# A change to a kernel

A Trainium2 kernel in raw Bass. Each change is traced through the code before it is run; then its result is given, and at the end why.

## The inputs

From the reference program:

~~~python
D_MODEL = 1024
BATCH = 1
SEQ = 1024
DEPTH = 1
CHUNK = 64
HEAD_DIM = 64
A_HEADS = 8
A_KV_HEADS = 2
A_GROUP = A_HEADS // A_KV_HEADS
WINDOW = 128
WINDOW_CHUNKS = WINDOW // CHUNK
BAND = WINDOW_CHUNKS * CHUNK
B_HEADS = 4
B_V_DIM = 2 * HEAD_DIM
Q_BLOCK = 128
A_Q = A_HEADS * HEAD_DIM
A_KV = A_KV_HEADS * HEAD_DIM
B_QK = B_HEADS * 2 * HEAD_DIM
B_V = B_HEADS * B_V_DIM
D_MIX = A_Q + B_V
D_IN = A_Q + 2 * A_KV + 2 * B_QK + B_V
SPLITS = [A_Q, A_Q + A_KV, A_Q + 2 * A_KV, A_Q + 2 * A_KV + B_QK, A_Q + 2 * A_KV + 2 * B_QK]
N_BUCKETS = 32
MAX_DISTANCE = 128
D_FF = 2816
CONV_WIDTH = 3
D_PLE = 256
NEG_INF = -1e30
EPS = 1e-6
kernel_name = 'hybrid_swa_sink_diffattn_convffn_block'
_drawn_inputs = setup_inputs
def setup_inputs(seed: int = 0) -> dict:
    key = jax.random.key(seed)
    ks = jax.random.split(key, 20)
    f32 = jnp.float32
    nrm = lambda k, shp, sc: jax.random.normal(k, shp, f32) * sc
    return {
        'x': nrm(ks[0], (BATCH, SEQ, D_MODEL), 1.0),
        'p': nrm(ks[1], (DEPTH, BATCH, SEQ, D_PLE), 1.0),
        'w_in': nrm(ks[2], (DEPTH, D_MODEL, D_IN), D_MODEL ** -0.5),
        'w_out': nrm(ks[3], (DEPTH, D_MIX, D_MODEL), D_MIX ** -0.5),
        'sinks': nrm(ks[4], (DEPTH, A_HEADS), 0.5),
        'lambda_q': nrm(ks[5], (DEPTH, 2, HEAD_DIM), 0.1),
        'lambda_k': nrm(ks[6], (DEPTH, 2, HEAD_DIM), 0.1),
        'subln_gain': 1.0 + nrm(ks[7], (DEPTH, B_V_DIM), 0.02),
        'rel_bias': nrm(ks[8], (N_BUCKETS, A_HEADS + B_HEADS), 0.5),
        'norm_mix': 1.0 + nrm(ks[9], (DEPTH, D_MODEL), 0.02),
        'norm_ffn': 1.0 + nrm(ks[10], (DEPTH, D_MODEL), 0.02),
        'norm_ple': 1.0 + nrm(ks[11], (DEPTH, D_MODEL), 0.02),
        'w_ffn_in': nrm(ks[12], (DEPTH, D_MODEL, 2 * D_FF), D_MODEL ** -0.5),
        'conv_w': nrm(ks[13], (DEPTH, CONV_WIDTH, D_FF), CONV_WIDTH ** -0.5),
        'conv_b': nrm(ks[14], (DEPTH, D_FF), 0.01),
        'w_ffn_out': nrm(ks[15], (DEPTH, D_FF, D_MODEL), D_FF ** -0.5),
        'w_ple': nrm(ks[16], (DEPTH, D_PLE, D_MODEL), D_PLE ** -0.5),
        'w_ple_gate': nrm(ks[17], (DEPTH, D_MODEL, D_MODEL), D_MODEL ** -0.5),
        'norm_final': 1.0 + nrm(ks[18], (D_MODEL,), 0.02),
    }
def setup_inputs(seed=0):
    import zlib
    import numpy as np
    out = dict(_drawn_inputs(seed))
    spreads = {}
    factors = {'sinks': 64.0,
     'subln_gain': 5.159,
     'norm_mix': 2.819,
     'norm_ffn': 4.352,
     'norm_ple': 64.0,
     'conv_b': 25.338,
     'norm_final': 8.444}
    for name, (base, spread) in spreads.items():
        noise = np.random.default_rng([zlib.crc32(name.encode()), seed]).standard_normal(out[name].shape)
        drawn = base * np.exp(spread * noise) if base else spread * noise
        out[name] = __import__('jax').numpy.asarray(drawn.astype(out[name].dtype))
    for name, factor in factors.items():
        out[name] = (out[name] * factor).astype(out[name].dtype)
    return out
~~~

## The kernel

This version passes the check below. Parts that the changes do not touch are left out, as marked.

~~~python
import math
from contextlib import ExitStack
import numpy as np
import concourse.bass as bass
from concourse import mybir
F32 = mybir.dt.float32
F32R = mybir.dt.float32r
ALU = mybir.AluOpType
ACT = mybir.ActivationFunctionType
AX = mybir.AxisListType
P = 128
D = 1024
SEQ = 1024
KD = D // P
NT = SEQ // P
CHUNK = 64
NCH = SEQ // CHUNK
HD = 64
AH, AKV, BH = 8, 2, 4
NB, MAXD = 32, 128
DFF = 2816
NF = DFF // P
DPLE = 256
KP = DPLE // P
EPS = 1e-6
LAMBDA_INIT = 0.8 - 0.6 * math.exp(-0.3 * 0)
Q_SCALE = HD ** -0.5
QA0, KA0, VA0 = 0, 512, 640
QB0, KB0, VB0 = 768, 1280, 1792
HALF = 512
REL0 = 255
NREL = 384
FAR_BUCKET = NB // 2 - 1
LOWEST = -3.0e38
NEG_INF = -1e30
SPLIT3 = ((0, 0), (0, 1), (1, 0))
def bucket_one_hot():
    rel = np.arange(NREL) - REL0
    nb = NB // 2
    n = np.abs(rel)
    exact = nb // 2
    nf = np.maximum(n, 1).astype(np.float32)
    large = exact + (np.log(nf / np.float32(exact)) / np.float32(math.log(MAXD / exact))
                     * np.float32(nb - exact)).astype(np.int32)
    large = np.minimum(large, nb - 1)
    bucket = np.where(rel > 0, nb, 0) + np.where(n < exact, n, large)
    return (bucket[None, :] == np.arange(NB)[:, None]).astype(np.float32)
def build(nc, x, p, w_in, w_out, sinks, lambda_q, lambda_k, subln_gain, rel_bias, norm_mix, norm_ffn,
# ... lines 49 to 54 left out
    def sb(stack, name, shape, dt=F32):
        return stack.enter_context(nc.sbuf_tensor(name, shape, dt))
    sems = {}
    def sem(name):
        sems[name] = ctx.enter_context(nc.semaphore(name))
        return sems[name]
    act_t = sb(ctx, "act_t", [P, 2, KD, SEQ], F32R)
    ident = sb(ctx, "ident", [P, P])
    cols = sb(ctx, "cols", [P, 4 * NF])
    stat = sb(ctx, "stat", [P, 64])
    ps = ctx.enter_context(nc.psum_tensor("ps", [P, 8, HALF], F32))
    psf = ps[:, :, :].rearrange("p b n -> p (b n)")
    k_a = sb(attn, "k_a", [P, 2, SEQ], F32R)
    v_a = sb(attn, "v_a", [P, 2 * NT, 2, P], F32R)
    w_sl = sb(attn, "w_sl", [P, 2, 2, KD, P], F32R)
    w_raw = sb(attn, "w_raw", [P, KD, P])
# ... lines 71 to 76 left out
    x_in = sb(early, "x_in", [P, 2, D])
    xs0 = sb(early, "xs0", [P, 2, D])
    g_mix = sb(early, "g_mix", [P, D])
    wv_raw = sb(early, "wv_raw", [P, 2, KD, P])
# ... lines 81 to 97 left out
    y_t = bias_a[:, 0, 0, :]
    wv_b = qk[:, :, :, :, :].rearrange("p a b c n -> p (a b c n)").rearrange("p (l k n) -> p l k n", l=2, k=KD)
    wv_a = w_sl[:, 1]
    q_a = qk[:, :, :, :, :].rearrange("p s a b n -> p (s a b n)").rearrange("p (s l c u q) -> p s l c u q",
                                                                           s=2, l=2, c=NCH, u=2)
    raw = sb(late, "raw", [P, 3, D])
    h = sb(late, "h", [P, NT, D])
    xs = sb(late, "xs", [P, 2, D])
# ... lines 106 to 109 left out
    wbuf = sb(late, "wbuf", [P, 16 * D], F32R)
    late.close()
    wo = wbuf[:, :].rearrange("p (l k n) -> p l k n", l=2, k=KD)
    wf = wbuf[:, 0:12 * D].rearrange("p (s l j n) -> p s l j n", s=2, l=2, j=3)
    ut = wbuf[:, 12 * D:16 * D].rearrange("p (s l n) -> p s l n", s=2, l=2)
    wp = wbuf[:, 0:4 * D].rearrange("p (l k n) -> p l k n", l=2, k=KP)
    pt = wbuf[:, 4 * D:5 * D].rearrange("p (s l n) -> p s l n", s=2, l=2)
    g_ple, g_fin = g_ffn, a_buf[:, 0:D]
    p_in = xs[:, 1, :].rearrange("p (s n) -> p s n", s=2)
    names = """a_stored ident_ready cols_in cols_t onehot_in brow_t brow_ready brow_out bias_in consts_in
# ... lines 120 to 122 left out
    b_scores b_max b_exp b_diff b_turned b_thi b_tlo b_pv b_part b_sum b_sq b_y b_yturned b_yhi b_ylo
     wo_hi wo_lo x_again mix_back oproj h_mid sq1 ms1 pow1 xs1_ready tr1 xhi1 xlo1 gffn_in
    rin rout f_hi f_lo f_in a_copied gelu_done conv_done u_ready u_hi u_lo f_out h_add pad_zero
     wg_hi wg_lo  gple_in sq2 ms2 pow2 xs2_ready tr2 xhi2 xlo2 gate_done pp_done
    sig_done gated h_new sq3 ms3 pow3 o_ready o_stored dve_self act_self pool_self""".split()
    for n in names:
        sem(n)
    S = type("S", (), sems)
    def ring(name, n):
        return [ctx.enter_context(nc.semaphore(f"{name}{k}")) for k in range(n)]
    x_loaded, wv_loaded, p_loaded = ring("x_loaded", 2), ring("wv_loaded", 2), ring("p_loaded", 2)
    raw_loaded = ring("raw_loaded", 3)
    b_stored = ring("b_stored", 2)
    tiles = [[(KA0, P)]]
# ... lines 137 to 142 left out
    NTILE = len(tiles)
    NUNIT = 2 * NTILE
    FIRST_UNITS = 6
    w_count = np.cumsum([16 * len(t) for t in tiles]).tolist()
    NA, NBS = 2 * NT, BH * NT
    def a_fill(n):
        return FIRST_UNITS + n // 2 if n < NA else None
    def b_fill(n):
        return FIRST_UNITS + NA // 2 + n // 2 if n < NBS - NT else None
    def e_a(n):
        return e_t[:, n % 3 // 2, n % 3 % 2, HALF:2 * HALF]
    def first_key(n, c):
        return HD if n % NT == 0 and c == 0 else 0
    def tile_dst(j, half, part):
        sl = slice(HALF * half, HALF * (half + 1))
        if j == 0:
            return k_a[:, part, sl]
        st, u = (j - 1) // 2, (j - 1) % 2
        if st < 2:
            return q_a[:, st, part, NCH // 2 * half:NCH // 2 * (half + 1), u, :]
        return qk[:, st % 2, u, part, sl]
    def unit_src(u):
        src = ps[:, unit_bank(u), :]
        return src.rearrange("p (c q) -> p c q", q=CHUNK) if 1 <= u // 2 <= 4 else src
    def is_query(j):
        return j > 0 and (j <= 4 or j % 2 == 1)
    def unit_bank(u):
        return u % 2 if u < FIRST_UNITS else 0
    w_in_v = w_in.rearrange("(k p) n -> p k n", p=P)
    w_fi = w_ffn_in.rearrange("(k p) n -> p k n", p=P)
    w_fo = w_ffn_out.rearrange("(f p) n -> f p n", p=P)
    def row(v, n):
        return bass.AP(v.tensor, v.offset, [[0, P], [1, n]])
    def bits(ap):
        return ap.bitcast(F32)
    block = ctx.enter_context(nc.Block())
    @block.sync
    def _(sp):
        sp.dma_start(x_in[:, 0, :], x[0:P, :]).then_inc(x_loaded[0], 16)
        sp.dma_start(g_mix[:, :], row(norm_mix, D)).then_inc(S.gain_in, 16)
        def load_v(r):
            if r >= 2:
                sp.wait_ge(S.wv_lo, r - 1)
            c = VB0 + P * r if r < 4 else VA0
            sp.dma_start(wv_raw[:, r % 2], w_in_v[:, :, c:c + P]).then_inc(wv_loaded[r % 2], 16)
        load_v(0)
        load_v(1)
        sp.dma_start(x_in[:, 1, :], x[P:2 * P, :]).then_inc(x_loaded[1], 16)
        sp.dma_start(prow[0:3 * NF, :], conv_w.rearrange("c (f p) -> (c f) p", p=P)).then_inc(S.cols_in, 16)
        sp.dma_start(prow[3 * NF:4 * NF, :], conv_b.rearrange("(f p) -> f p", p=P)).then_inc(S.cols_in, 16)
        sp.dma_start(oneh[:, :], onehot).then_inc(S.onehot_in, 16)
# ... lines 194 to 196 left out
            sp.dma_start(lqk[:, 2 + j], row(lambda_k[j], HD)).then_inc(S.consts_in, 16)
        sp.dma_start(sink_row[:, :], row(sinks, AH)).then_inc(S.consts_in, 16)
        sp.dma_start(farc[:, :], row(rel_bias[FAR_BUCKET, AH:AH + BH], BH)).then_inc(S.consts_in, 16)
        load_v(2)
        load_v(3)
        load_v(4)
        def load_w(j):
            if j >= 1:
                sp.wait_ge(S.w_lo, j)
            at = 0
            for c, n in tiles[j]:
                sp.dma_start(w_raw[:, :, at:at + n], w_in_v[:, :, c:c + n]).then_inc(S.w_loaded, 16)
                at += n
# ... lines 210 to 247 left out
        def mix_b_back(hh):
            for l in range(2):
                sp.dma_start(bits(act_t[:, l, 4 + hh, :]).rearrange("d (i q) -> d i q", q=P),
                             mix_b[hh * NT:(hh + 1) * NT, :, l, :].rearrange("i d q -> d i q")).then_inc(S.mix_back, 16)
# ... lines 252 to 286 left out
        def load_in(f, at):
            sp.dma_start(raw[:, 0, :].rearrange("p (k n) -> p k n", k=KD), at(w_fi, f)).then_inc(S.rin, 16)
            sp.dma_start(raw[:, 1, :].rearrange("p (k n) -> p k n", k=KD), at(w_fi, f, NF)).then_inc(S.rin, 16)
        def cols_at(w, f, skip=0):
            return w[:, :, bass.ds((f + skip) * P, P)]
# ... lines 292 to 299 left out
        def load_g(r):
            src = w_ple_gate[r * P:(r + 1) * P, :] if r < KD else w_ple[(r - KD) * P:(r - KD + 1) * P, :]
            sp.dma_start(raw[:, (KD + r) % 3, :], src).then_inc(raw_loaded[(KD + r) % 3], 16)
        for r in range(KD + KP):
            if (KD + r) % 3 == 2 and r < 3:
                sp.wait_ge(S.f_lo, NF + 1)
            if r >= 3:
                sp.wait_ge(S.wg_lo, r - 2)
            load_g(r)
        sp.wait_ge(S.xlo1, NT)
        sp.dma_start(g_ple[:, :], row(norm_ple, D)).then_inc(S.gple_in, 16)
        sp.wait_ge(S.conv_done, NF)
        sp.dma_start(g_fin, row(norm_final, D)).then_inc(S.gple_in, 16)
        for t in range(2):
            sp.dma_start(p_in[:, t, 0:DPLE], p[t * P:(t + 1) * P, :]).then_inc(p_loaded[t % 2], 16)
        for t in range(2, NT):
            sp.wait_ge(S.tr2, t - 1)
            sp.dma_start(p_in[:, t % 2, 0:DPLE], p[t * P:(t + 1) * P, :]).then_inc(p_loaded[t % 2], 16)
# ... lines 318 to 326 left out
    def _(pool):
# ... lines 328 to 332 left out
        def power(src, dst, ready, done, n):
            pool.wait_ge(ready, n + 1)
            nc.gpsimd.tensor_tensor(dst, src, stat[:, 63:64], ALU.pow).then_inc(done, 1)
# ... lines 336 to 338 left out
        def link(ins):
            chain[0] += 1
            ins.then_inc(S.pool_self, 1)
            pool.wait_ge(S.pool_self, chain[0])
# ... lines 343 to 356 left out
            nc.gpsimd.tensor_tensor(y_t[:, :], o, g_sub[:, :], ALU.mult).then_inc(S.b_y, 1)
        for t in range(NT):
            power(stat[:, t:t + 1], stat[:, 8 + t:9 + t], S.ms1, S.pow1, t)
        power(stat[:, 20:21], stat[:, 28:29], S.ms2, S.pow2, 0)
        for t in range(NT + 1):
            if t + 1 < NT:
                power(stat[:, 21 + t:22 + t], stat[:, 29 + t:30 + t], S.ms2, S.pow2, t + 1)
# ... lines 364 to 366 left out
    def _(act):
        def copy(dst, src, done, scale=1.0):
            nc.scalar.activation(dst, src, ACT.Copy, scale=scale).then_inc(done, 1)
        def square(src, junk, acc, done):
            nc.scalar.activation(junk, src, ACT.Square, accum_out=acc).then_inc(done, 1)
        def split_v(r):
            act.wait_ge(wv_loaded[r % 2], 16 * (r // 2 + 1))
            dst = wv_b[:, 0, :, P * r:P * r + P] if r < 4 else wv_a[:, 0]
            copy(dst, wv_raw[:, r % 2], S.wv_hi)
        def split_w(j):
            act.wait_ge(S.w_loaded, w_count[j])
            if j == 1:
                act.wait_ge(S.vproj, NT)
            if j >= 2:
                act.wait_ge(S.unit_done, 2 * (j - 1))
            copy(w_sl[:, j % 2, 0], w_raw[:, :, :], S.w_hi)
        for t in range(NT + 2):
            if t < NT:
                act.wait_ge(x_loaded[t % 2], 16 * (t // 2 + 1))
                if t >= 2:
                    act.wait_ge(S.tr0, t - 1)
                square(x_in[:, t % 2, :], xs0[:, t % 2, :], stat[:, 56 + t % 2:57 + t % 2], S.sq0)
            if t == 0:
                split_v(0)
                split_v(1)
                act.wait_ge(S.cols_t, 1)
                copy(cols[:, :], ps[:, 7, 0:4 * NF], S.act_self)
                act.wait_ge(S.brow_t, 1)
                copy(brow[:, :], ps[0:AH + BH, 6, 0:NREL], S.brow_ready)
            if t == 1:
                split_v(2)
                split_v(3)
                split_v(4)
            if t == 5:
                split_w(0)
# ... lines 402 to 412 left out
        def unit_hi(u):
            j, half = u // 2, u % 2
            act.wait_ge(S.unit_done, u + 1)
            copy(tile_dst(j, half, 0), unit_src(u), S.unit_hi, Q_SCALE if is_query(j) else 1.0)
# ... lines 417 to 426 left out
        def after_unit(u):
            if u % 2 == 1 and next_w[0] < NTILE:
                split_w(next_w[0])
                next_w[0] += 1
# ... lines 431 to 446 left out
        def fill_hi(u, n):
            if u is not None and n % 2 == 1:
                unit_hi(u)
                after_unit(u)
# ... lines 451 to 500 left out
                act.wait_ge(S.b_sum, m + 1)
                square(o_t[:, :], o_sb[:, 0, :], stat[:, 16 + 3 * (m % 2):17 + 3 * (m % 2)], S.b_sq)
            fill_hi(b_fill(n), n)
        act.wait_ge(S.b_ylo, NBS)
        for k in range(KD):
            act.wait_ge(raw_loaded[k % 3], 16 * (k // 3 + 1))
            copy(wo[:, 0, k, :], raw[:, k % 3, :], S.wo_hi)
        for t in range(NT + 1):
            if t < NT:
                act.wait_ge(S.h_mid, t + 1)
                if t >= 2:
                    act.wait_ge(S.tr1, t - 1)
                square(h[:, t, :], xs[:, t % 2, :], stat[:, 56 + t % 2:57 + t % 2], S.sq1)
            if t >= 1:
                act.wait_ge(S.tr1, t)
                b = 4 + 2 * ((t - 1) % 2)
                copy(act_t[:, 0, :, (t - 1) * P:t * P], ps[:, b:b + 2, :].rearrange("p b (k n) -> p (b k) n", k=4),
                     S.xhi1)
        def f_split_hi(f, s, first=False, last=False):
            if not last:
                act.wait_ge(S.rin, 32 * f + 32)
            if not first:
                act.wait_ge(S.rout, 16 * f)
            for j in range(3):
                if (first and j == 2) or (last and j < 2):
                    continue
                ins = nc.scalar.activation(wf[:, s, 0, j, :], raw[:, j, :], ACT.Copy)
            ins.then_inc(S.f_hi, 1)
        def f_act(f, s, nothing=None):
            act.wait_ge(S.f_in, f + 1)
            copy(a_buf[:, 2:2 + SEQ], ps[:, 0:2, :].rearrange("p b n -> p (b n)"), S.a_copied)
            act.wait_ge(S.conv_done, f + 1)
            nc.scalar.activation(gel[:, :], conv[:, :], ACT.Gelu).then_inc(S.gelu_done, 1)
            act.wait_ge(S.u_ready, f + 1)
            copy(ut[:, s, 0, :], conv[:, :], S.u_hi)
        act.wait_ge(S.oproj, NT)
        f_split_hi(0, 0, first=True)
        f_split_hi(1, 1)
        act.wait_ge(S.pad_zero, 1)
        f_act(0, 0)
# ... lines 541 to 545 left out
                act.wait_ge(S.f_out, 2 * NT * f)
                f_split_hi(f + 2, (1 + d) % 2)
        for f in range(NF - 3, NF):
            f_act(f, f % 2)
            if f + 2 <= NF:
                act.wait_ge(S.f_out, 2 * NT * f)
                f_split_hi(f + 2, f % 2, last=f + 2 == NF)
        for r in range(KD + KP):
            act.wait_ge(raw_loaded[(KD + r) % 3], 16 * ((KD + r) // 3 + 1))
            if r == KD:
                act.wait_ge(S.f_out, 2 * NT * NF)
            dst = act_t[:, 0, r, :] if r < KD else wp[:, 0, r - KD, :]
            copy(dst, raw[:, (KD + r) % 3, :], S.wg_hi)
        def ple_norm(t):
            act.wait_ge(S.h_add, 2 * NT * NF)
            if t >= 1:
                act.wait_ge(S.tr2, t)
            square(h[:, t, :], xs[:, 0, :], stat[:, 56 + t % 2:57 + t % 2], S.sq2)
        def ple_hi(t):
            act.wait_ge(S.tr2, t + 1)
            if t >= 2:
                act.wait_ge(S.pp_done, t - 1)
            nc.scalar.activation(ut[:, t % 2, 0, :], ps[:, 0:2, :].rearrange("p b n -> p (b n)"), ACT.Copy)
            copy(pt[:, t % 2, 0, :], ps[:, 2, 0:DPLE], S.xhi2)
        ple_norm(0)
        ple_hi(0)
        for t in range(NT + 1):
            if t >= 1:
                act.wait_ge(S.h_new, t)
                square(h[:, t - 1, :], conv[:, :], stat[:, 58 + t % 2:59 + t % 2], S.sq3)
# ... lines 576 to 585 left out
    def _(dve):
        self_n = [0]
        def link(ins):
            self_n[0] += 1
            ins.then_inc(S.dve_self, 1)
            dve.wait_ge(S.dve_self, self_n[0])
        def low(dst, src, hi, done, scale=None):
            if scale is None:
                ins = nc.vector.tensor_tensor(dst, src, hi.bitcast(F32), ALU.subtract)
            else:
                ins = nc.vector.scalar_tensor_tensor(out=dst, in0=src, scalar=scale, in1=hi.bitcast(F32),
                                                     op0=ALU.mult, op1=ALU.subtract)
            if done is not None:
                ins.then_inc(done, 1)
            return ins
        def mean_eps(src, dst, width, done):
            nc.vector.tensor_scalar(dst, src, 1.0 / width, EPS, ALU.mult, ALU.add).then_inc(done, 1)
        def split_v(r):
            dve.wait_ge(S.wv_hi, r + 1)
            dst = wv_b[:, :, :, P * r:P * r + P] if r < 4 else wv_a
            low(dst[:, 1], wv_raw[:, r % 2], dst[:, 0], S.wv_lo)
        def split_w(j):
            dve.wait_ge(S.w_hi, j + 1)
            low(w_sl[:, j % 2, 1], w_raw[:, :, :], w_sl[:, j % 2, 0], S.w_lo)
        for t in range(NT + 2):
            if t < NT:
                dve.wait_ge(S.sq0, t + 1)
                mean_eps(stat[:, 56 + t % 2:57 + t % 2], stat[:, t:t + 1], D, S.ms0)
            if t == 0:
                split_v(0)
                split_v(1)
                dve.wait_ge(S.gain_in, 16)
            if t < NT:
                dve.wait_ge(S.pow0, t + 1)
                nc.vector.scalar_tensor_tensor(out=xs0[:, t % 2, :], in0=x_in[:, t % 2, :],
                                               scalar=stat[:, 8 + t:9 + t], in1=g_mix[:, :],
                                               op0=ALU.mult, op1=ALU.mult).then_inc(S.xs0_ready, 1)
            if t == 1:
                split_v(2)
                split_v(3)
                split_v(4)
            if t == 5:
                split_w(0)
# ... lines 629 to 653 left out
        def unit_lo(u):
            j, half = u // 2, u % 2
            dve.wait_ge(S.unit_hi, u + 1)
            low(tile_dst(j, half, 1), unit_src(u), tile_dst(j, half, 0), S.unit_lo,
                Q_SCALE if is_query(j) else None)
# ... lines 659 to 666 left out
        def after_unit(u):
            if u % 2 == 1 and next_w[0] < NTILE:
                split_w(next_w[0])
                next_w[0] += 1
# ... lines 671 to 716 left out
        def fill_lo(u, n):
            if u is not None and n % 2 == 1:
                unit_lo(u)
                after_unit(u)
# ... lines 721 to 781 left out
                dve.wait_ge(S.b_thi, m + 1)
                low(a_t[:, 1, 0:w], psf[:, 5 * HALF:5 * HALF + w], a_t[:, 0, 0:w], S.b_tlo)
            fill_lo(b_fill(n), n)
        for k in range(KD):
            dve.wait_ge(S.wo_hi, k + 1)
            low(wo[:, 1, k, :], raw[:, k % 3, :], wo[:, 0, k, :], S.wo_lo)
        dve.wait_ge(S.x_again, 16 * NT)
        dve.wait_ge(S.gffn_in, 16)
        for t in range(NT + 1):
# ... lines 791 to 797 left out
                dve.wait_ge(S.pow1, t + 1)
                nc.vector.scalar_tensor_tensor(out=xs[:, t % 2, :], in0=h[:, t, :], scalar=stat[:, 8 + t:9 + t],
                                               in1=g_ffn[:, :], op0=ALU.mult, op1=ALU.mult).then_inc(S.xs1_ready, 1)
            if t >= 1:
                dve.wait_ge(S.xhi1, t)
                b = 4 + 2 * ((t - 1) % 2)
                sl = slice((t - 1) * P, t * P)
                low(act_t[:, 1, :, sl], ps[:, b:b + 2, :].rearrange("p b (k n) -> p (b k) n", k=4),
                    act_t[:, 0, :, sl], S.xlo1)
        nc.vector.memset(a_buf[:, 0:2], 0.0).then_inc(S.pad_zero, 1)
        def f_split_lo(f, s, first=False, last=False):
            dve.wait_ge(S.f_hi, f + 1)
            for j in range(3):
                if (first and j == 2) or (last and j < 2):
                    continue
                ins = low(wf[:, s, 1, j, :], raw[:, j, :], wf[:, s, 0, j, :], None)
            ins.then_inc(S.f_lo, 1)
        conv_n = self_n[0]
        def f_dve(f, s):
            dve.wait_ge(S.a_copied, f + 1)
            def tap(j):
                return cols[:, bass.ds(f + NF * j, 1)]
            nc.vector.tensor_scalar(conv[:, :], a_buf[:, 0:SEQ], tap(0), tap(3), ALU.mult, ALU.add
                                    ).then_inc(S.dve_self, 1)
            dve.wait_ge(S.dve_self, 2 * f + (conv_n + 1))
            nc.vector.scalar_tensor_tensor(out=conv[:, :], in0=a_buf[:, 1:1 + SEQ], scalar=tap(1), in1=conv[:, :],
                                           op0=ALU.mult, op1=ALU.add).then_inc(S.dve_self, 1)
            dve.wait_ge(S.dve_self, 2 * f + (conv_n + 2))
            nc.vector.scalar_tensor_tensor(out=conv[:, :], in0=a_buf[:, 2:2 + SEQ], scalar=tap(2), in1=conv[:, :],
                                           op0=ALU.mult, op1=ALU.add).then_inc(S.conv_done, 1)
            dve.wait_ge(S.gelu_done, f + 1)
            nc.vector.tensor_tensor(conv[:, :], ps[:, 2:4, :].rearrange("p b n -> p (b n)"), gel[:, :],
                                    ALU.mult).then_inc(S.u_ready, 1)
            dve.wait_ge(S.u_hi, f + 1)
            low(ut[:, s, 1, :], conv[:, :], ut[:, s, 0, :], S.u_lo)
        def f_adds(f):
            for g in range(2 * NT):
                t, half = g // 2, g % 2
                sl = slice(HALF * half, HALF * half + HALF)
                dve.wait_ge(S.f_out, 2 * NT * f + (g + 1))
                nc.vector.tensor_tensor(h[:, t, sl], ps[:, 4 + g % 4, :], h[:, t, sl], ALU.add).then_inc(S.h_add, 1)
        f_split_lo(0, 0, first=True)
        f_split_lo(1, 1)
        f_dve(0, 0)
        f_split_lo(2, 0)
# ... lines 843 to 845 left out
                f_adds(f - 1)
                f_dve(f, (1 + d) % 2)
                f_split_lo(f + 2, (1 + d) % 2)
        for f in range(NF - 3, NF):
            f_adds(f - 1)
            f_dve(f, f % 2)
            if f + 2 <= NF:
                f_split_lo(f + 2, f % 2, last=f + 2 == NF)
        for r in range(KD):
            dve.wait_ge(S.wg_hi, r + 1)
            low(act_t[:, 1, r, :], raw[:, (KD + r) % 3, :], act_t[:, 0, r, :], S.wg_lo)
        f_adds(NF - 1)
        for r in range(KD, KD + KP):
            dve.wait_ge(S.wg_hi, r + 1)
            low(wp[:, 1, r - KD, :], raw[:, (KD + r) % 3, :], wp[:, 0, r - KD, :], S.wg_lo)
        dve.wait_ge(S.gple_in, 32)
        def ple_norm(t):
            dve.wait_ge(S.sq2, t + 1)
            mean_eps(stat[:, 56 + t % 2:57 + t % 2], stat[:, 20 + t:21 + t], D, S.ms2)
            dve.wait_ge(S.pow2, t + 1)
            nc.vector.scalar_tensor_tensor(out=xs[:, 0, :], in0=h[:, t, :], scalar=stat[:, 28 + t:29 + t],
                                           in1=g_ple[:, :], op0=ALU.mult, op1=ALU.mult).then_inc(S.xs2_ready, 1)
        def ple_lo(t):
            dve.wait_ge(S.xhi2, t + 1)
            low(ut[:, t % 2, 1, :], ps[:, 0:2, :].rearrange("p b n -> p (b n)"), ut[:, t % 2, 0, :], None)
            low(pt[:, t % 2, 1, :], ps[:, 2, 0:DPLE], pt[:, t % 2, 0, :], S.xlo2)
        ple_norm(0)
        ple_lo(0)
        for t in range(NT + 1):
            if t >= 1:
                m = t - 1
                dve.wait_ge(S.sig_done, m + 1)
# ... lines 878 to 895 left out
    def _(pe):
        def mm(dst, lhs, rhs, start, stop):
            return nc.tensor.matmul(dst, lhs, rhs, start=start, stop=stop)
# ... lines 899 to 903 left out
        def turn8(src, bank, done):
            for k in range(KD):
                ins = nc.tensor.transpose(psf[:, bank * HALF + k * P:bank * HALF + (k + 1) * P],
                                          src[:, k * P:(k + 1) * P], ident[:, :])
            ins.then_inc(done, 1)
# ... lines 909 to 948 left out
        def a_out(m, g, c):
            return ps[0:HD, 6 + m % 2, 2 * P * g:2 * P * (g + 1)].rearrange("d (e c q) -> d e c q", e=2, c=2)[:, :, c, :]
# ... lines 951 to 1077 left out
        def f_in(f, s, first=False):
            pe.wait_ge(S.f_lo, f + 1)
            for j in range(2):
                if not first:
                    pe.wait_ge((S.a_copied, S.u_ready)[j], f)
                for half in range(2):
                    for k in range(KD):
                        for n, (a, b) in enumerate(SPLIT3):
                            ins = mm(ps[:, 2 * j + half, :], wf[:, s, a, j, k * P:(k + 1) * P],
                                     act_t[:, b, k, HALF * half:HALF * (half + 1)],
                                     k == 0 and n == 0, k == KD - 1 and n == 2)
            ins.then_inc(S.f_in, 1)
        def f_out(f, s, first=False):
            pe.wait_ge(S.f_lo, f + 2)
            pe.wait_ge(S.u_lo, f + 1)
            for g in range(2 * NT):
                t, half = g // 2, g % 2
                if g >= 4 or not first:
                    pe.wait_ge(S.h_add, 2 * NT * f + (g - 3))
                for n, (a, b) in enumerate(SPLIT3):
                    ins = mm(ps[:, 4 + g % 4, :], ut[:, s, a, t * P:(t + 1) * P],
                             wf[:, 1 - s, b, 2, HALF * half:HALF * (half + 1)], n == 0, n == 2)
                ins.then_inc(S.f_out, 1)
        pe.wait_ge(S.xlo1, NT)
        f_in(0, 0, first=True)
        f_in(1, 1)
        f_out(0, 0, first=True)
# ... lines 1105 to 1109 left out
        for f in range(NF - 2, NF):
            f_in(f, f % 2)
            f_out(f - 1, (f - 1) % 2)
        f_out(NF - 1, (NF - 1) % 2)
        def ple_turn(t):
            pe.wait_ge(S.xs2_ready, t + 1)
            pe.wait_ge(p_loaded[t % 2], 16 * (t // 2 + 1))
            if t >= 1:
                pe.wait_ge(S.xlo2, t)
            for k in range(KP):
                nc.tensor.transpose(ps[:, 2, k * P:(k + 1) * P], p_in[:, t % 2, k * P:(k + 1) * P], ident[:, :])
            turn8(xs[:, 0, :], 0, S.tr2)
        ple_turn(0)
        for t in range(NT):
            pe.wait_ge(S.xlo2, t + 1)
            if t == 0:
                pe.wait_ge(S.wg_lo, KD + KP)
            if t >= 1:
                pe.wait_ge(S.sig_done, t)
            for k in range(KD):
                for n, (a, b) in enumerate(SPLIT3):
                    for half in range(2):
                        ins = mm(ps[:, 3 + half, :], ut[:, t % 2, a, k * P:(k + 1) * P],
                                 act_t[:, b, k, HALF * half:HALF * (half + 1)],
                                 k == 0 and n == 0, k == KD - 1 and n == 2)
            ins.then_inc(S.gate_done, 1)
            if t + 1 < NT:
                ple_turn(t + 1)
            if t >= 1:
                pe.wait_ge(S.gated, t)
            for k in range(KP):
                for n, (a, b) in enumerate(SPLIT3):
# ... lines 1142 to 1147 left out
_INS = ['x', 'p', 'w_in', 'w_out', 'sinks', 'lambda_q', 'lambda_k', 'subln_gain', 'rel_bias', 'norm_mix',
        'norm_ffn', 'norm_ple', 'w_ffn_in', 'conv_w', 'conv_b', 'w_ffn_out', 'w_ple', 'w_ple_gate', 'norm_final']
def kernel(**inputs):
# ... lines 1151 to 1154 left out
    for name in _INS:
# ... lines 1156 to 1161 left out
        args.append(nc.dram_tensor(f"in_{name}", a.shape, F32, kind="ExternalInput").ap())
    oh = bucket_one_hot()
    arrays["in_onehot"] = oh
    args.append(nc.dram_tensor("in_onehot", oh.shape, F32, kind="ExternalInput").ap())
    args.append(nc.dram_tensor("out_0", (SEQ, D), F32, kind="ExternalOutput").ap())
    args.append(nc.dram_tensor("bias_rows", (AH + BH, P, NREL), F32).ap())
    args.append(nc.dram_tensor("mix_a", (2 * NT, HD, 2, HALF), F32).ap())
    args.append(nc.dram_tensor("mix_b", (BH * NT, P, 2, P), F32).ap())
# ... lines 1170 to 1173 left out
~~~

## The check

Each version is built for the chip and then run in the instruction-level simulator with its race detector on. The run must end, and the outputs must be finite and agree with the reference within bounds. A version can fail by a data race, a semaphore race, a deadlock, NaN or inf, wrong values, a read of memory that it has not written, or a refusal by the build. The simulator fills memory that was never written with NaN and refuses most reads of bytes that still belong to an earlier tile.

## Change 1, to the kernel above

~~~diff
--- before.py
+++ after.py
@@ -98,6 +98,9 @@
     y_t = bias_a[:, 0, 0, :]
     wv_b = qk[:, :, :, :, :].rearrange("p a b c n -> p (a b c n)").rearrange("p (l k n) -> p l k n", l=2, k=KD)
     wv_a = w_sl[:, 1]
+    raws = [wv_raw[:, 0], wv_raw[:, 1]] + [v.bitcast(F32).rearrange("p (k n) -> p k n", k=KD)
+                                           for v in (k_a[:, 0, :], k_a[:, 1, :])]
+    raws = [wv_raw[:, 0], wv_raw[:, 1], w_raw[:, :, :], x_in[:, 0, :].rearrange("p (k n) -> p k n", k=KD), xs0[:, 0, :].rearrange("p (k n) -> p k n", k=KD)]
     q_a = qk[:, :, :, :, :].rearrange("p s a b n -> p (s a b n)").rearrange("p (s l c u q) -> p s l c u q",
                                                                            s=2, l=2, c=NCH, u=2)
     raw = sb(late, "raw", [P, 3, D])
@@ -112,8 +115,8 @@
     wo = wbuf[:, :].rearrange("p (l k n) -> p l k n", l=2, k=KD)
     wf = wbuf[:, 0:12 * D].rearrange("p (s l j n) -> p s l j n", s=2, l=2, j=3)
     ut = wbuf[:, 12 * D:16 * D].rearrange("p (s l n) -> p s l n", s=2, l=2)
-    wp = wbuf[:, 0:4 * D].rearrange("p (l k n) -> p l k n", l=2, k=KP)
-    pt = wbuf[:, 4 * D:5 * D].rearrange("p (s l n) -> p s l n", s=2, l=2)
+    wp = wbuf[:, 6 * D:10 * D].rearrange("p (l k n) -> p l k n", l=2, k=KP)
+    pt = wbuf[:, 0:D].rearrange("p (s l n) -> p s l n", s=2, l=2)
     g_ple, g_fin = g_ffn, a_buf[:, 0:D]
     p_in = xs[:, 1, :].rearrange("p (s n) -> p s n", s=2)
     names = """a_stored ident_ready cols_in cols_t onehot_in brow_t brow_ready brow_out bias_in consts_in
@@ -123,14 +126,14 @@
     b_scores b_max b_exp b_diff b_turned b_thi b_tlo b_pv b_part b_sum b_sq b_y b_yturned b_yhi b_ylo
      wo_hi wo_lo x_again mix_back oproj h_mid sq1 ms1 pow1 xs1_ready tr1 xhi1 xlo1 gffn_in
     rin rout f_hi f_lo f_in a_copied gelu_done conv_done u_ready u_hi u_lo f_out h_add pad_zero
-     wg_hi wg_lo  gple_in sq2 ms2 pow2 xs2_ready tr2 xhi2 xlo2 gate_done pp_done
+     wg_hi wg_lo  gple_in gfin_in sq2 ms2 pow2 xs2_ready tr2 xhi2 xlo2 gate_done pp_done
     sig_done gated h_new sq3 ms3 pow3 o_ready o_stored dve_self act_self pool_self""".split()
     for n in names:
         sem(n)
     S = type("S", (), sems)
     def ring(name, n):
         return [ctx.enter_context(nc.semaphore(f"{name}{k}")) for k in range(n)]
-    x_loaded, wv_loaded, p_loaded = ring("x_loaded", 2), ring("wv_loaded", 2), ring("p_loaded", 2)
+    x_loaded, wv_loaded, p_loaded = ring("x_loaded", 2), ring("wv_loaded", 5), ring("p_loaded", 2)
     raw_loaded = ring("raw_loaded", 3)
     b_stored = ring("b_stored", 2)
     tiles = [[(KA0, P)]]
@@ -181,12 +184,13 @@
         sp.dma_start(x_in[:, 0, :], x[0:P, :]).then_inc(x_loaded[0], 16)
         sp.dma_start(g_mix[:, :], row(norm_mix, D)).then_inc(S.gain_in, 16)
         def load_v(r):
-            if r >= 2:
-                sp.wait_ge(S.wv_lo, r - 1)
             c = VB0 + P * r if r < 4 else VA0
-            sp.dma_start(wv_raw[:, r % 2], w_in_v[:, :, c:c + P]).then_inc(wv_loaded[r % 2], 16)
+            sp.dma_start(raws[r], w_in_v[:, :, c:c + P]).then_inc(wv_loaded[r], 16)
         load_v(0)
         load_v(1)
+        load_v(2)
+        load_v(3)
+        load_v(4)
         sp.dma_start(x_in[:, 1, :], x[P:2 * P, :]).then_inc(x_loaded[1], 16)
         sp.dma_start(prow[0:3 * NF, :], conv_w.rearrange("c (f p) -> (c f) p", p=P)).then_inc(S.cols_in, 16)
         sp.dma_start(prow[3 * NF:4 * NF, :], conv_b.rearrange("(f p) -> f p", p=P)).then_inc(S.cols_in, 16)
@@ -197,9 +201,6 @@
             sp.dma_start(lqk[:, 2 + j], row(lambda_k[j], HD)).then_inc(S.consts_in, 16)
         sp.dma_start(sink_row[:, :], row(sinks, AH)).then_inc(S.consts_in, 16)
         sp.dma_start(farc[:, :], row(rel_bias[FAR_BUCKET, AH:AH + BH], BH)).then_inc(S.consts_in, 16)
-        load_v(2)
-        load_v(3)
-        load_v(4)
         def load_w(j):
             if j >= 1:
                 sp.wait_ge(S.w_lo, j)
@@ -300,18 +301,18 @@
         def load_g(r):
             src = w_ple_gate[r * P:(r + 1) * P, :] if r < KD else w_ple[(r - KD) * P:(r - KD + 1) * P, :]
             sp.dma_start(raw[:, (KD + r) % 3, :], src).then_inc(raw_loaded[(KD + r) % 3], 16)
+        sp.wait_ge(S.xlo1, NT)
+        sp.dma_start(g_ple[:, :], row(norm_ple, D)).then_inc(S.gple_in, 16)
+        for t in range(2):
+            sp.dma_start(p_in[:, t, 0:DPLE], p[t * P:(t + 1) * P, :]).then_inc(p_loaded[t % 2], 16)
         for r in range(KD + KP):
             if (KD + r) % 3 == 2 and r < 3:
                 sp.wait_ge(S.f_lo, NF + 1)
             if r >= 3:
                 sp.wait_ge(S.wg_lo, r - 2)
             load_g(r)
-        sp.wait_ge(S.xlo1, NT)
-        sp.dma_start(g_ple[:, :], row(norm_ple, D)).then_inc(S.gple_in, 16)
         sp.wait_ge(S.conv_done, NF)
-        sp.dma_start(g_fin, row(norm_final, D)).then_inc(S.gple_in, 16)
-        for t in range(2):
-            sp.dma_start(p_in[:, t, 0:DPLE], p[t * P:(t + 1) * P, :]).then_inc(p_loaded[t % 2], 16)
+        sp.dma_start(g_fin, row(norm_final, D)).then_inc(S.gfin_in, 16)
         for t in range(2, NT):
             sp.wait_ge(S.tr2, t - 1)
             sp.dma_start(p_in[:, t % 2, 0:DPLE], p[t * P:(t + 1) * P, :]).then_inc(p_loaded[t % 2], 16)
@@ -357,7 +358,13 @@
             nc.gpsimd.tensor_tensor(y_t[:, :], o, g_sub[:, :], ALU.mult).then_inc(S.b_y, 1)
         for t in range(NT):
             power(stat[:, t:t + 1], stat[:, 8 + t:9 + t], S.ms1, S.pow1, t)
-        power(stat[:, 20:21], stat[:, 28:29], S.ms2, S.pow2, 0)
+        for r in range(KD + KP):
+            pool.wait_ge(S.wg_hi, r + 1)
+            dst = act_t[:, :, r, :] if r < KD else wp[:, :, r - KD, :]
+            nc.gpsimd.tensor_tensor(dst[:, 1], raw[:, (KD + r) % 3, :], dst[:, 0].bitcast(F32), ALU.subtract
+                                    ).then_inc(S.wg_lo, 1)
+            if r == 5:
+                power(stat[:, 20:21], stat[:, 28:29], S.ms2, S.pow2, 0)
         for t in range(NT + 1):
             if t + 1 < NT:
                 power(stat[:, 21 + t:22 + t], stat[:, 29 + t:30 + t], S.ms2, S.pow2, t + 1)
@@ -370,9 +377,9 @@
         def square(src, junk, acc, done):
             nc.scalar.activation(junk, src, ACT.Square, accum_out=acc).then_inc(done, 1)
         def split_v(r):
-            act.wait_ge(wv_loaded[r % 2], 16 * (r // 2 + 1))
+            act.wait_ge(wv_loaded[r], 16)
             dst = wv_b[:, 0, :, P * r:P * r + P] if r < 4 else wv_a[:, 0]
-            copy(dst, wv_raw[:, r % 2], S.wv_hi)
+            copy(dst, raws[r], S.wv_hi)
         def split_w(j):
             act.wait_ge(S.w_loaded, w_count[j])
             if j == 1:
@@ -501,6 +508,16 @@
                 act.wait_ge(S.b_sum, m + 1)
                 square(o_t[:, :], o_sb[:, 0, :], stat[:, 16 + 3 * (m % 2):17 + 3 * (m % 2)], S.b_sq)
             fill_hi(b_fill(n), n)
+        def f_split_hi(f, s, first=False, last=False):
+            if not last:
+                act.wait_ge(S.rin, 32 * f + 32)
+            if not first:
+                act.wait_ge(S.rout, 16 * f)
+            for j in range(3):
+                if (first and j == 2) or (last and j < 2):
+                    continue
+                ins = nc.scalar.activation(wf[:, s, 0, j, :], raw[:, j, :], ACT.Copy)
+            ins.then_inc(S.f_hi, 1)
         act.wait_ge(S.b_ylo, NBS)
         for k in range(KD):
             act.wait_ge(raw_loaded[k % 3], 16 * (k // 3 + 1))
@@ -511,30 +528,31 @@
                 if t >= 2:
                     act.wait_ge(S.tr1, t - 1)
                 square(h[:, t, :], xs[:, t % 2, :], stat[:, 56 + t % 2:57 + t % 2], S.sq1)
+            if t == NT:
+                act.wait_ge(S.oproj, NT)
+                f_split_hi(0, 0, first=True)
             if t >= 1:
                 act.wait_ge(S.tr1, t)
                 b = 4 + 2 * ((t - 1) % 2)
                 copy(act_t[:, 0, :, (t - 1) * P:t * P], ps[:, b:b + 2, :].rearrange("p b (k n) -> p (b k) n", k=4),
                      S.xhi1)
-        def f_split_hi(f, s, first=False, last=False):
-            if not last:
-                act.wait_ge(S.rin, 32 * f + 32)
-            if not first:
-                act.wait_ge(S.rout, 16 * f)
-            for j in range(3):
-                if (first and j == 2) or (last and j < 2):
-                    continue
-                ins = nc.scalar.activation(wf[:, s, 0, j, :], raw[:, j, :], ACT.Copy)
-            ins.then_inc(S.f_hi, 1)
-        def f_act(f, s, nothing=None):
+        def wg_split(r):
+            act.wait_ge(raw_loaded[(KD + r) % 3], 16 * ((KD + r) // 3 + 1))
+            if r == KD:
+                act.wait_ge(S.f_out, 2 * NT * (NF - 1))
+            dst = act_t[:, 0, r, :] if r < KD else wp[:, 0, r - KD, :]
+            copy(dst, raw[:, (KD + r) % 3, :], S.wg_hi)
+        def f_act(f, s, last=False):
             act.wait_ge(S.f_in, f + 1)
             copy(a_buf[:, 2:2 + SEQ], ps[:, 0:2, :].rearrange("p b n -> p (b n)"), S.a_copied)
+            if last:
+                wg_split(0)
+                wg_split(1)
+                wg_split(2)
             act.wait_ge(S.conv_done, f + 1)
             nc.scalar.activation(gel[:, :], conv[:, :], ACT.Gelu).then_inc(S.gelu_done, 1)
             act.wait_ge(S.u_ready, f + 1)
             copy(ut[:, s, 0, :], conv[:, :], S.u_hi)
-        act.wait_ge(S.oproj, NT)
-        f_split_hi(0, 0, first=True)
         f_split_hi(1, 1)
         act.wait_ge(S.pad_zero, 1)
         f_act(0, 0)
@@ -546,18 +564,12 @@
                 act.wait_ge(S.f_out, 2 * NT * f)
                 f_split_hi(f + 2, (1 + d) % 2)
         for f in range(NF - 3, NF):
-            f_act(f, f % 2)
+            f_act(f, f % 2, last=f == NF - 1)
             if f + 2 <= NF:
                 act.wait_ge(S.f_out, 2 * NT * f)
                 f_split_hi(f + 2, f % 2, last=f + 2 == NF)
-        for r in range(KD + KP):
-            act.wait_ge(raw_loaded[(KD + r) % 3], 16 * ((KD + r) // 3 + 1))
-            if r == KD:
-                act.wait_ge(S.f_out, 2 * NT * NF)
-            dst = act_t[:, 0, r, :] if r < KD else wp[:, 0, r - KD, :]
-            copy(dst, raw[:, (KD + r) % 3, :], S.wg_hi)
         def ple_norm(t):
-            act.wait_ge(S.h_add, 2 * NT * NF)
+            act.wait_ge(S.h_add, 2 * NT * (NF - 1) + 2 * (t + 1))
             if t >= 1:
                 act.wait_ge(S.tr2, t)
             square(h[:, t, :], xs[:, 0, :], stat[:, 56 + t % 2:57 + t % 2], S.sq2)
@@ -565,10 +577,16 @@
             act.wait_ge(S.tr2, t + 1)
             if t >= 2:
                 act.wait_ge(S.pp_done, t - 1)
+            else:
+                act.wait_ge(S.f_out, 2 * NT * (NF - 1 + t))
             nc.scalar.activation(ut[:, t % 2, 0, :], ps[:, 0:2, :].rearrange("p b n -> p (b n)"), ACT.Copy)
             copy(pt[:, t % 2, 0, :], ps[:, 2, 0:DPLE], S.xhi2)
+        for r in range(3, 6):
+            wg_split(r)
         ple_norm(0)
         ple_hi(0)
+        for r in range(6, KD + KP):
+            wg_split(r)
         for t in range(NT + 1):
             if t >= 1:
                 act.wait_ge(S.h_new, t)
@@ -603,7 +621,7 @@
         def split_v(r):
             dve.wait_ge(S.wv_hi, r + 1)
             dst = wv_b[:, :, :, P * r:P * r + P] if r < 4 else wv_a
-            low(dst[:, 1], wv_raw[:, r % 2], dst[:, 0], S.wv_lo)
+            low(dst[:, 1], raws[r], dst[:, 0], S.wv_lo)
         def split_w(j):
             dve.wait_ge(S.w_hi, j + 1)
             low(w_sl[:, j % 2, 1], w_raw[:, :, :], w_sl[:, j % 2, 0], S.w_lo)
@@ -782,6 +800,13 @@
                 dve.wait_ge(S.b_thi, m + 1)
                 low(a_t[:, 1, 0:w], psf[:, 5 * HALF:5 * HALF + w], a_t[:, 0, 0:w], S.b_tlo)
             fill_lo(b_fill(n), n)
+        def f_split_lo(f, s, first=False, last=False):
+            dve.wait_ge(S.f_hi, f + 1)
+            for j in range(3):
+                if (first and j == 2) or (last and j < 2):
+                    continue
+                ins = low(wf[:, s, 1, j, :], raw[:, j, :], wf[:, s, 0, j, :], None)
+            ins.then_inc(S.f_lo, 1)
         for k in range(KD):
             dve.wait_ge(S.wo_hi, k + 1)
             low(wo[:, 1, k, :], raw[:, k % 3, :], wo[:, 0, k, :], S.wo_lo)
@@ -798,6 +823,8 @@
                 dve.wait_ge(S.pow1, t + 1)
                 nc.vector.scalar_tensor_tensor(out=xs[:, t % 2, :], in0=h[:, t, :], scalar=stat[:, 8 + t:9 + t],
                                                in1=g_ffn[:, :], op0=ALU.mult, op1=ALU.mult).then_inc(S.xs1_ready, 1)
+            if t == NT:
+                f_split_lo(0, 0, first=True)
             if t >= 1:
                 dve.wait_ge(S.xhi1, t)
                 b = 4 + 2 * ((t - 1) % 2)
@@ -805,38 +832,38 @@
                 low(act_t[:, 1, :, sl], ps[:, b:b + 2, :].rearrange("p b (k n) -> p (b k) n", k=4),
                     act_t[:, 0, :, sl], S.xlo1)
         nc.vector.memset(a_buf[:, 0:2], 0.0).then_inc(S.pad_zero, 1)
-        def f_split_lo(f, s, first=False, last=False):
-            dve.wait_ge(S.f_hi, f + 1)
-            for j in range(3):
-                if (first and j == 2) or (last and j < 2):
-                    continue
-                ins = low(wf[:, s, 1, j, :], raw[:, j, :], wf[:, s, 0, j, :], None)
-            ins.then_inc(S.f_lo, 1)
         conv_n = self_n[0]
-        def f_dve(f, s):
+        def f_dve(f, s, adds=None):
             dve.wait_ge(S.a_copied, f + 1)
             def tap(j):
                 return cols[:, bass.ds(f + NF * j, 1)]
             nc.vector.tensor_scalar(conv[:, :], a_buf[:, 0:SEQ], tap(0), tap(3), ALU.mult, ALU.add
                                     ).then_inc(S.dve_self, 1)
+            if adds:
+                adds(2)
             dve.wait_ge(S.dve_self, 2 * f + (conv_n + 1))
             nc.vector.scalar_tensor_tensor(out=conv[:, :], in0=a_buf[:, 1:1 + SEQ], scalar=tap(1), in1=conv[:, :],
                                            op0=ALU.mult, op1=ALU.add).then_inc(S.dve_self, 1)
+            if adds:
+                adds(2)
             dve.wait_ge(S.dve_self, 2 * f + (conv_n + 2))
             nc.vector.scalar_tensor_tensor(out=conv[:, :], in0=a_buf[:, 2:2 + SEQ], scalar=tap(2), in1=conv[:, :],
                                            op0=ALU.mult, op1=ALU.add).then_inc(S.conv_done, 1)
+            if adds:
+                adds(3)
             dve.wait_ge(S.gelu_done, f + 1)
             nc.vector.tensor_tensor(conv[:, :], ps[:, 2:4, :].rearrange("p b n -> p (b n)"), gel[:, :],
                                     ALU.mult).then_inc(S.u_ready, 1)
+            if adds:
+                adds(2)
             dve.wait_ge(S.u_hi, f + 1)
             low(ut[:, s, 1, :], conv[:, :], ut[:, s, 0, :], S.u_lo)
-        def f_adds(f):
-            for g in range(2 * NT):
+        def f_adds(f, g0=0, g1=2 * NT):
+            for g in range(g0, g1):
                 t, half = g // 2, g % 2
                 sl = slice(HALF * half, HALF * half + HALF)
                 dve.wait_ge(S.f_out, 2 * NT * f + (g + 1))
                 nc.vector.tensor_tensor(h[:, t, sl], ps[:, 4 + g % 4, :], h[:, t, sl], ALU.add).then_inc(S.h_add, 1)
-        f_split_lo(0, 0, first=True)
         f_split_lo(1, 1)
         f_dve(0, 0)
         f_split_lo(2, 0)
@@ -846,19 +873,20 @@
                 f_adds(f - 1)
                 f_dve(f, (1 + d) % 2)
                 f_split_lo(f + 2, (1 + d) % 2)
+        at = [0]
+        def adds(count):
+            f_adds(NF - 2, at[0], at[0] + count)
+            at[0] += count
         for f in range(NF - 3, NF):
-            f_adds(f - 1)
-            f_dve(f, f % 2)
+            if f < NF - 1:
+                f_adds(f - 1)
+                f_dve(f, f % 2)
+            else:
+                adds(3)
+                f_dve(f, f % 2, adds)
+                adds(2 * NT - at[0])
             if f + 2 <= NF:
                 f_split_lo(f + 2, f % 2, last=f + 2 == NF)
-        for r in range(KD):
-            dve.wait_ge(S.wg_hi, r + 1)
-            low(act_t[:, 1, r, :], raw[:, (KD + r) % 3, :], act_t[:, 0, r, :], S.wg_lo)
-        f_adds(NF - 1)
-        for r in range(KD, KD + KP):
-            dve.wait_ge(S.wg_hi, r + 1)
-            low(wp[:, 1, r - KD, :], raw[:, (KD + r) % 3, :], wp[:, 0, r - KD, :], S.wg_lo)
-        dve.wait_ge(S.gple_in, 32)
         def ple_norm(t):
             dve.wait_ge(S.sq2, t + 1)
             mean_eps(stat[:, 56 + t % 2:57 + t % 2], stat[:, 20 + t:21 + t], D, S.ms2)
@@ -869,8 +897,12 @@
             dve.wait_ge(S.xhi2, t + 1)
             low(ut[:, t % 2, 1, :], ps[:, 0:2, :].rearrange("p b n -> p (b n)"), ut[:, t % 2, 0, :], None)
             low(pt[:, t % 2, 1, :], ps[:, 2, 0:DPLE], pt[:, t % 2, 0, :], S.xlo2)
+        dve.wait_ge(S.gple_in, 16)
+        f_adds(NF - 1, 0, 4)
         ple_norm(0)
+        f_adds(NF - 1, 4)
         ple_lo(0)
+        dve.wait_ge(S.gfin_in, 16)
         for t in range(NT + 1):
             if t >= 1:
                 m = t - 1
@@ -1087,7 +1119,7 @@
                                      act_t[:, b, k, HALF * half:HALF * (half + 1)],
                                      k == 0 and n == 0, k == KD - 1 and n == 2)
             ins.then_inc(S.f_in, 1)
-        def f_out(f, s, first=False):
+        def f_out(f, s, first=False, last=False):
             pe.wait_ge(S.f_lo, f + 2)
             pe.wait_ge(S.u_lo, f + 1)
             for g in range(2 * NT):
@@ -1098,6 +1130,16 @@
                     ins = mm(ps[:, 4 + g % 4, :], ut[:, s, a, t * P:(t + 1) * P],
                              wf[:, 1 - s, b, 2, HALF * half:HALF * (half + 1)], n == 0, n == 2)
                 ins.then_inc(S.f_out, 1)
+                if last and g == 11:
+                    ple_turn(0)
+        def ple_turn(t):
+            pe.wait_ge(S.xs2_ready, t + 1)
+            pe.wait_ge(p_loaded[t % 2], 16 * (t // 2 + 1))
+            if t >= 1:
+                pe.wait_ge(S.xlo2, t)
+            for k in range(KP):
+                nc.tensor.transpose(ps[:, 2, k * P:(k + 1) * P], p_in[:, t % 2, k * P:(k + 1) * P], ident[:, :])
+            turn8(xs[:, 0, :], 0, S.tr2)
         pe.wait_ge(S.xlo1, NT)
         f_in(0, 0, first=True)
         f_in(1, 1)
@@ -1110,23 +1152,16 @@
         for f in range(NF - 2, NF):
             f_in(f, f % 2)
             f_out(f - 1, (f - 1) % 2)
-        f_out(NF - 1, (NF - 1) % 2)
-        def ple_turn(t):
-            pe.wait_ge(S.xs2_ready, t + 1)
-            pe.wait_ge(p_loaded[t % 2], 16 * (t // 2 + 1))
-            if t >= 1:
-                pe.wait_ge(S.xlo2, t)
-            for k in range(KP):
-                nc.tensor.transpose(ps[:, 2, k * P:(k + 1) * P], p_in[:, t % 2, k * P:(k + 1) * P], ident[:, :])
-            turn8(xs[:, 0, :], 0, S.tr2)
-        ple_turn(0)
+        f_out(NF - 1, (NF - 1) % 2, last=True)
         for t in range(NT):
             pe.wait_ge(S.xlo2, t + 1)
             if t == 0:
-                pe.wait_ge(S.wg_lo, KD + KP)
+                pe.wait_ge(S.h_add, 2 * NT * NF)
             if t >= 1:
                 pe.wait_ge(S.sig_done, t)
             for k in range(KD):
+                if t == 0:
+                    pe.wait_ge(S.wg_lo, k + 1)
                 for n, (a, b) in enumerate(SPLIT3):
                     for half in range(2):
                         ins = mm(ps[:, 3 + half, :], ut[:, t % 2, a, k * P:(k + 1) * P],
@@ -1135,6 +1170,8 @@
             ins.then_inc(S.gate_done, 1)
             if t + 1 < NT:
                 ple_turn(t + 1)
+            if t == 0:
+                pe.wait_ge(S.wg_lo, KD + KP)
             if t >= 1:
                 pe.wait_ge(S.gated, t)
             for k in range(KP):
~~~

### Trace

1. Hunks in order.
 - `raws` is assigned twice; the second binding stands: `wv_raw[:, 0]`, `wv_raw[:, 1]`, `w_raw`, `x_in[:, 0, :]`, `xs0[:, 0, :]`.
 - `wp` moves to `wbuf` 6D..10D, `pt` to 0..D.
 - `gfin_in` is added; the `wv_loaded` ring grows to 5.
 - `load_v` loses its `wv_lo` wait, targets `raws[r]`, and all five loads go ahead of the second x tile; the later calls are removed.
 - SP loads `g_ple` and `p_in` before the `load_g` loop; `g_fin` counts on `gfin_in`.
 - GpSimd takes the gate weights' low parts, with the first `pow2` after r=5.
 - ScalarE: `split_v` reads `raws[r]`; `f_split_hi(0)` moves to t==NT; `wg_split` goes into the last `f_act` and around `ple_norm(0)`; the waits in `ple_norm` and `ple_hi` change.
 - VectorE: `split_v` reads `raws[r]`; `f_split_lo(0)` moves; the adds of f=NF-2 are interleaved into the last `f_dve`; those of NF-1 are split around `ple_norm(0)`.
 - TensorE: `ple_turn(0)` goes after g=11 of the last `f_out`; the waits on `h_add` and `wg_lo` change.

2. The second `raws` list: shapes and binding. The first list's `k_a` views are built and dropped. `x_in[:, 0, :]` is [128, 1024], rearranged with k=8 to [128, 8, 128], which matches `w_in_v[:, :, c:c + P]` and `wv_b[:, 0, :, P * r:P * r + P]`. All members are F32 and no storage is added. Legal; the operands build.

3. SP's first trips, issue by issue:
 - `sp.dma_start(x_in[:, 0, :], x[0:P, :]).then_inc(x_loaded[0], 16)`
 - `g_mix` load
 - `load_v(0)` to `wv_raw[:, 0]`, `load_v(1)` to `wv_raw[:, 1]`
 - `load_v(2)` to `w_raw`
 - `load_v(3)`, c = 1792 + 384 = 2176, to `x_in[:, 0, :]`
 - `load_v(4)`, c = 640, to `xs0[:, 0, :]`

 The removed block was `if r >= 2: sp.wait_ge(S.wv_lo, r - 1)`, and nothing replaces it. SP performs no wait at all in this stretch.

4. Does anything order `load_v(3)` after the x load into the same 4 KiB per partition? Both DMAs write `x_in[:, 0, :]`, both issued from SP, with no wait on `x_loaded[0]` between them. The Trainium skill's DMA page states that two DMAs through the same engine are not ordered, and that only the completion semaphore gives the ordering. So two writes to the same bytes are unordered, on every schedule.

5. Does anything order `load_v(3)` after the readers of x tile 0? ScalarE at t=0 waits `x_loaded[0]` for 16 and runs `square(x_in[:, 0, :], xs0[:, 0, :], ...)`. VectorE at t=0 runs `scalar_tensor_tensor(out=xs0[:, t % 2, :], in0=x_in[:, t % 2, :], ...)` after `pow0`. SP waits on neither `sq0` nor `xs0_ready` before the load. ScalarE waits on `wv_loaded[3]` only in `split_v(3)` at t=1, after its reads. These reads are therefore unordered with the DMA's write too. If the weights land first, tile 0's values would also be wrong, but the unordered access comes before any output comparison.

6. `xs0[:, 0, :]` and `load_v(4)`. Writers of these bytes: ScalarE's junk output of `square` at t=0, VectorE's normalised tile at t=0, and the DMA. The wait `act.wait_ge(wv_loaded[4], 16)` stands in `split_v(4)` at t=1, after both engine writes were issued. Nothing puts the DMA before or after them. A second conflict of the same kind.

7. `w_raw` and `load_v(2)`. Later `load_w(0)` writes `w_raw` with no `w_lo` wait for j=0. The call to `load_w(0)` is in left-out lines, so whether another wait precedes it is not seen; left open.

8. `wv_loaded` with five semaphores: each has one increment of 16 and one wait of 16. No mixed counting; four semaphores are added in all, against the 256 on the core, of which some are reserved, with the full list not printed.

9. Tail storage. `wf` slot s=1 spans 6D..12D. `wp` at 6D..10D covers `wf[:, 1, 0, 0..2]` and `wf[:, 1, 1, 0]`. Readers: `f_in(21)` has s=1, and `f_out(20)` with s=0 reads `wf[:, 1, b, 2]`. `f_out(21)` reads slot 0. `wg_split(8)` waits `f_out` 16*21 = 336, which ends `f_out(20)`, itself issued after `f_in(21)`. Covered. `pt` at 0..D is `wf[:, 0, 0, 0]`, last read by `f_in(20)`; `f_out(21)` reads j=2 at 2D and 5D only. `ple_hi(0)` waits 336, and `ple_hi(1)` waits 352 before touching `ut[:, 1]`. Covered.

10. Interleaved adds: 3 + 2 + 2 + 3 + 2 = 12, then 16 - 12 = 4. Each add of f=20 waits `f_out` 320 + g + 1, and `f_out(20)` is issued after `f_in(21)`. `adds(3)` before the `a_copied` wait asks for `f_out` 323, needing `u_lo` 21, which the preceding `f_dve(20)` supplied. No cycle here.

11. Last `f_out` with `ple_turn(0)` at g=11: it needs `xs2_ready` 1. VectorE does four adds of f=21, and ScalarE's `ple_norm(0)` needs `h_add` 338, already met by two of them. `pow2` comes from GpSimd after r=5, fed by `wg_split(0..5)`; SP loads r=3..5 as `wg_lo` reaches 1..3. TensorE's g=8 needs 5 adds of f=21, the fifth of which comes in `f_adds(NF - 1, 4)` after `ple_norm(0)`; that norm does not need TensorE beyond g=3. The ring is open; no deadlock appears.

12. GpSimd's low parts: `tensor_tensor` with `raw` and `act_t` or `wp`, all SBUF, so the PSUM ban is not touched. SP refills `raw` slot (8 + r) % 3 after `wg_lo` r-2, now incremented by the GpSimd reader, which itself waited on `wg_hi`. Good.

13. Early `p_in` and `g_ple`: both follow `sp.wait_ge(S.xlo1, NT)`, by which time `tr1` and VectorE's `g_ffn` reads for all tiles are done. Closed by that line. TensorE's gate matmuls write banks 3 and 4, after `h_add` 352, so the adds have drained bank 4.

14. Weighing. The tail re-ordering closes on the printed waits. The head does not: SP writes `x_in[:, 0, :]` twice and `xs0[:, 0, :]` once with no wait among the x load, ScalarE's and VectorE's t=0 work, and `load_v(3)`/`load_v(4)`. This holds on every schedule and is met in the first instructions, before wrong values could reach an output. Forecast: the race detector stops the run on unordered accesses to `x_in` slot 0 or `xs0` slot 0.

Verdict before the run: it fails with a data race (chance of passing: 2 in 100).

### Result

The version failed with a data race.

~~~text
RaceCondition: Single-core race (core 0)
WRITE(x_in) without proper synchronization with prior op WRITE(x_in) that updates x_loaded0 to 16, but this WRITE only waited on x_loaded0 >= 0. Both are SDMA packets (numbered per (queue, engine) ring, over the whole run, in the order their producers registered them): prior is packets on HWDGE queue of SP (qSPDynamicHW) engines 0,1,2,3,4,5,6,7,8,9,10,11,12,13,14,15 (#0 on engine 0); current is packets on HWDGE queue of SP (qSPDynamicHW) engines 0,1,2,3,4,5,6,7,8,9,10,11,12,13,14,15 (#5 on engine 0): same ring (engine 0), but no packet from #0 up to (not including) #5 carries DMB or WB, and a  [cut]
Prior Instruction I-52 :  SP DMACopy out=[dt.float32@x_in_set:[[2048, 128], [1, 1024]]] in=[dt.float32@in_x_set:[[1024, 128], [1, 1024]]] queue=qSPDynamicHW mode=Copy oob_is_err=True cce_op=AluOpType.bypass single_packet=False ant_dge_precooked=True  update:S[x_loaded0]+=16
Current Instruction I-57 :  SP DMACopy out=[dt.float32@x_in_set:[[2048, 128], [128, 8], [1, 128]]] in=[dt.float32@in_w_in_set+2176:[[2304, 128], [294912, 8], [1, 128]]] queue=qSPDynamicHW mode=Copy oob_is_err=True cce_op=AluOpType.bypass single_packet=False ant_dge_precooked=True  update:S[wv_loaded3]+=16
~~~

## Why change 1 failed

Another version passed the same check. Against the failing version:

~~~diff
--- before.py
+++ after.py
@@ -98,9 +98,8 @@
     y_t = bias_a[:, 0, 0, :]
     wv_b = qk[:, :, :, :, :].rearrange("p a b c n -> p (a b c n)").rearrange("p (l k n) -> p l k n", l=2, k=KD)
     wv_a = w_sl[:, 1]
-    raws = [wv_raw[:, 0], wv_raw[:, 1]] + [v.bitcast(F32).rearrange("p (k n) -> p k n", k=KD)
-                                           for v in (k_a[:, 0, :], k_a[:, 1, :])]
-    raws = [wv_raw[:, 0], wv_raw[:, 1], w_raw[:, :, :], x_in[:, 0, :].rearrange("p (k n) -> p k n", k=KD), xs0[:, 0, :].rearrange("p (k n) -> p k n", k=KD)]
+    raws = [wv_raw[:, 0], wv_raw[:, 1], w_raw[:, :, :],
+            xs0[:, 1, :].rearrange("p (k n) -> p k n", k=KD), wv_raw[:, 0]]
     q_a = qk[:, :, :, :, :].rearrange("p s a b n -> p (s a b n)").rearrange("p (s l c u q) -> p s l c u q",
                                                                            s=2, l=2, c=NCH, u=2)
     raw = sb(late, "raw", [P, 3, D])
@@ -185,12 +184,13 @@
         sp.dma_start(g_mix[:, :], row(norm_mix, D)).then_inc(S.gain_in, 16)
         def load_v(r):
             c = VB0 + P * r if r < 4 else VA0
+            if r == 4:
+                sp.wait_ge(S.wv_lo, 1)
             sp.dma_start(raws[r], w_in_v[:, :, c:c + P]).then_inc(wv_loaded[r], 16)
         load_v(0)
         load_v(1)
         load_v(2)
         load_v(3)
-        load_v(4)
         sp.dma_start(x_in[:, 1, :], x[P:2 * P, :]).then_inc(x_loaded[1], 16)
         sp.dma_start(prow[0:3 * NF, :], conv_w.rearrange("c (f p) -> (c f) p", p=P)).then_inc(S.cols_in, 16)
         sp.dma_start(prow[3 * NF:4 * NF, :], conv_b.rearrange("(f p) -> f p", p=P)).then_inc(S.cols_in, 16)
@@ -201,8 +201,11 @@
             sp.dma_start(lqk[:, 2 + j], row(lambda_k[j], HD)).then_inc(S.consts_in, 16)
         sp.dma_start(sink_row[:, :], row(sinks, AH)).then_inc(S.consts_in, 16)
         sp.dma_start(farc[:, :], row(rel_bias[FAR_BUCKET, AH:AH + BH], BH)).then_inc(S.consts_in, 16)
+        load_v(4)
         def load_w(j):
-            if j >= 1:
+            if j == 0:
+                sp.wait_ge(S.wv_lo, 3)
+            else:
                 sp.wait_ge(S.w_lo, j)
             at = 0
             for c, n in tiles[j]:
@@ -390,19 +393,19 @@
         for t in range(NT + 2):
             if t < NT:
                 act.wait_ge(x_loaded[t % 2], 16 * (t // 2 + 1))
+                if t == 1:
+                    act.wait_ge(S.wv_lo, 4)
                 if t >= 2:
                     act.wait_ge(S.tr0, t - 1)
                 square(x_in[:, t % 2, :], xs0[:, t % 2, :], stat[:, 56 + t % 2:57 + t % 2], S.sq0)
             if t == 0:
-                split_v(0)
-                split_v(1)
+                for r in range(4):
+                    split_v(r)
                 act.wait_ge(S.cols_t, 1)
                 copy(cols[:, :], ps[:, 7, 0:4 * NF], S.act_self)
                 act.wait_ge(S.brow_t, 1)
                 copy(brow[:, :], ps[0:AH + BH, 6, 0:NREL], S.brow_ready)
             if t == 1:
-                split_v(2)
-                split_v(3)
                 split_v(4)
             if t == 5:
                 split_w(0)
@@ -631,16 +634,16 @@
                 mean_eps(stat[:, 56 + t % 2:57 + t % 2], stat[:, t:t + 1], D, S.ms0)
             if t == 0:
                 split_v(0)
-                split_v(1)
                 dve.wait_ge(S.gain_in, 16)
             if t < NT:
                 dve.wait_ge(S.pow0, t + 1)
                 nc.vector.scalar_tensor_tensor(out=xs0[:, t % 2, :], in0=x_in[:, t % 2, :],
                                                scalar=stat[:, 8 + t:9 + t], in1=g_mix[:, :],
                                                op0=ALU.mult, op1=ALU.mult).then_inc(S.xs0_ready, 1)
+            if t == 0:
+                for r in range(1, 4):
+                    split_v(r)
             if t == 1:
-                split_v(2)
-                split_v(3)
                 split_v(4)
             if t == 5:
                 split_w(0)
~~~

The second `raws` list makes `raws[3]` the view `x_in[:, 0, :]`. SP first issues `sp.dma_start(x_in[:, 0, :], x[0:P, :])`, then `g_mix` and `load_v(0)` to `load_v(3)`, with no wait among them. `load_v(3)` is the sixth packet on the ring, #5, and reads `w_in` at column 1792 + 384 = 2176, as I-57 does. It writes the bytes of I-52 while SP "only waited on x_loaded0 >= 0".

The deciding rule, from the Trainium skill's DMA page and matched by the message, is that two DMAs on one queue that write the same bytes are not ordered by the queue; a wait on the first's completion semaphore orders them.

In the passing kernel `wv_raw` was a separate buffer, and `sp.wait_ge(S.wv_lo, r - 1)` guarded its reuse.

The repair's new list sends the fourth load to `xs0[:, 1, :]`, unused so early, and the fifth to `wv_raw[:, 0]` after `sp.wait_ge(S.wv_lo, 1)`. `act.wait_ge(S.wv_lo, 4)` keeps ScalarE's junk write off `xs0[:, 1, :]` until the low parts are done, and splits 2 and 3 join 0 and 1 at t=0 on both engines so that wait can be met. This is a cure.

A chip would be harmed too (not run): weights and x share bytes unordered, and x tile 0 can be overwritten before `square` reads it.

The trace in hindsight. The forecast was right. Steps 3 and 4 decided it: the issue list, column 2176 and the missing wait match I-52 and I-57.

Step 6 goes further than the printed code in "after both engine writes were issued": no wait that ScalarE has passed by then is seen to depend on VectorE's t=0 `xs0` write (`cols_t` and `brow_t` are incremented in left-out lines), so only ScalarE's own write is known to be issued. The conflict on `xs0[:, 0, :]` stands, not run; the passing version lacks it, since that view has left the list.

Step 7 rested on a left-out call. The result does not settle it, though the repair's `sp.wait_ge(S.wv_lo, 3)` for `j == 0` makes the doubt likely real.

The recounted sums 12, 323, 336, 338 and 352 hold. The passing version keeps the tail reordering, which supports steps 9 to 13.

To carry over. When a DMA's target is moved into a borrowed buffer and its wait is dropped, list every earlier DMA and engine access to those bytes and find what orders each, such as a semaphore wait on the issuing queue; sharing a queue does not order two writes.
